# A change to a kernel

A Trainium2 kernel in Tile. Each change is traced through the code before it is run; then its result is given, and at the end why.

## The inputs

From the reference program:

~~~python
D_MODEL = 1024
BATCH = 1
SEQ = 512
DEPTH = 2
HEAD_DIM = 64
ROPE_DIM = HEAD_DIM // 4
ROPE_THETA = 500000.0
Q_BLOCK = 128
FOX_HEADS = D_MODEL // (2 * HEAD_DIM)
NSA_HEADS = D_MODEL // (2 * HEAD_DIM)
NSA_KV_GROUPS = 2
NSA_HPG = NSA_HEADS // NSA_KV_GROUPS
CMP_BLOCK = 32
CMP_STRIDE = 16
CMP_HIDDEN = 2 * HEAD_DIM
SLC_BLOCK = 64
SLC_TOPK = 16
WINDOW = 512
DIFF_HEADS = D_MODEL // (2 * HEAD_DIM)
MEM_TOKENS = 256
MEM_HEADS = 4
D_FF = 256 * math.ceil(8 * D_MODEL / 3 / 256)
N_EVEN = (DEPTH + 1) // 2
N_ODD = DEPTH // 2
RMS_EPS = 1e-6
FOX_W = FOX_HEADS * HEAD_DIM
NSA_W = NSA_HEADS * HEAD_DIM
NSA_KV_W = NSA_KV_GROUPS * HEAD_DIM
EVEN_SPLITS = (FOX_W, FOX_W, FOX_W, FOX_HEADS, NSA_W) + (NSA_KV_W,) * 6 + (3 * NSA_HEADS,)
EVEN_IN = sum(EVEN_SPLITS)
MIX_W = FOX_W + NSA_W
DIFF_QK_W = DIFF_HEADS * 2 * HEAD_DIM
DIFF_V_W = DIFF_HEADS * 2 * HEAD_DIM
ODD_IN = 2 * DIFF_QK_W + DIFF_V_W
MEM_W = MEM_HEADS * HEAD_DIM
~~~

The reference program's inputs, by name, type and shape:

~~~text
x: float32 [1, 512, 1024]
mem: float32 [1, 256, 1024]
positions: int32 [1, 512]
sandwich_g: float32 [2, 6, 1024]
mem_norm_g: float32 [2, 1024]
ev_w_in: float32 [1, 1024, 2848]
ev_fox_fbias: float32 [1, 8]
ev_cmp_pos_k: float32 [1, 32, 64]
ev_cmp_w1_k: float32 [1, 2048, 128]
ev_cmp_w2_k: float32 [1, 128, 64]
ev_cmp_pos_v: float32 [1, 32, 64]
ev_cmp_w1_v: float32 [1, 2048, 128]
ev_cmp_w2_v: float32 [1, 128, 64]
ev_w_out: float32 [1, 1024, 1024]
od_w_in: float32 [1, 1024, 3072]
od_lambda: float32 [1, 4, 64]
od_subln_g: float32 [1, 128]
od_w_out: float32 [1, 1024, 1024]
ca_wq: float32 [2, 1024, 256]
ca_wk: float32 [2, 1024, 256]
ca_wv: float32 [2, 1024, 256]
ca_wo: float32 [2, 256, 1024]
ffn_wg: float32 [2, 1024, 2816]
ffn_wu: float32 [2, 1024, 2816]
ffn_wd: float32 [2, 2816, 1024]
~~~

## The kernel

This version passes the check below. Parts that the changes do not touch are left out, as marked.

~~~python
import heapq
import math
from contextlib import ExitStack
import numpy as np
import concourse.bass as bass
import concourse.tile as tile
from concourse import mybir
from concourse.masks import make_identity
from concourse._compat import with_exitstack
F32 = mybir.dt.float32
F32R = mybir.dt.float32r
I32 = mybir.dt.int32
# ... lines 13 to 15 left out
PSUM = bass.MemoryType.PSUM
P = 128
T = 512
NT = T // P
D = 1024
KO = D // P
H = 8
DH = 64
# ... lines 24 to 26 left out
MEM = 256
NMB = MEM // P
NC_CMP = 31
# ... lines 30 to 45 stand in the diff
    backs = []
    for front, back in parts:
        front()
        backs.append(back)
        if len(backs) > n:
            backs.pop(0)()
        yield
    for b in backs:
        b()
    yield
def drain(g):
    for _ in g:
        pass
# ... lines 59 to 74 left out
        self.ops, self.seen, self.tags, self.caps, self.rows = [], {}, {}, {}, {}
# ... lines 76 to 78 left out
    def tile(self, pool, shape, dtype, tag, bufs):
        t = pool.tile(shape, dtype, tag=tag, name=tag, bufs=bufs)
        self.tags[t[:].tensor.name] = tag
        self.caps[tag] = bufs
        self.rows[t[:].tensor.name] = t[:].ap[0][0]
        return t
    def region(self, ap):
        dims = list(ap.ap)
        step, np_ = dims[0]
        row = self.rows.get(ap.tensor.name, step)
# ... lines 89 to 108 left out
            if ap.space == bass.MemoryType.DRAM and not str(ap.tensor.name).startswith("xsave"):
# ... lines 110 to 112 left out
                op["tiles"].add(name)
# ... lines 114 to 134 left out
        for _, k in list(ap.ap)[1:]:
# ... lines 136 to 170 left out
        ops = self.ops
# ... lines 172 to 179 left out
        for _ in range(self.ROUNDS):
# ... lines 181 to 188 left out
        self.span, self.at, self.fin, out = best[:4]
        return out
    def backward(self, run):
        span, at, fin, out, reuse = run
        ops, n = self.ops, len(self.ops)
# ... lines 194 to 201 left out
        ready = {e: [] for e in engines}
# ... lines 203 to 234 left out
        ops, eng, succ = self.ops, self.eng, self.succ
# ... lines 236 to 239 left out
            for t in o["tiles"]:
# ... lines 241 to 251 left out
            for t in o["tiles"]:
                start.setdefault(t, i)
                final[t] = i
        last = {}
        ready = {e: [] for e in ("tensor", "vector", "scalar", "gpsimd", "sync")}
# ... lines 257 to 260 left out
        at, ends = [0.0] * n, [0.0] * n
# ... lines 262 to 265 left out
            want = [t for t in ops[i]["tiles"] if t not in held]
# ... lines 267 to 318 left out
                    for t in ops[i]["tiles"]:
# ... lines 320 to 373 left out
class Trunk:
    def __init__(self, ctx, tc, a, out):
# ... lines 376 to 378 left out
        self.ps = ctx.enter_context(tc.tile_pool(name="ps", bufs=1, space=PSUM))
        self.pool_lo = False
        self.banks = {"mm": 2, "s": 3, "t": 2, "o": 1}
    def bank(self, tag):
        return self.nc.tile(self.ps, [P, 512], F32, "ps_" + tag, self.banks[tag])
    def tile(self, shape, dtype, tag, bufs=1):
        return self.nc.tile(self.sb, shape, dtype, tag, bufs)
    def mm(self, ps, L, R, first, last):
        (lh, ll), (rh, rl) = L, R
        mmul = self.nc.tensor.matmul
        mmul(ps, lh, rh, start=first, stop=False)
# ... lines 390 to 396 stand in the diff
        for dst, src in pieces:
            nc.sync.dma_start(dst(raw), src)
        if where is None:
            hi, lo = [self.tile([P, 1024], F32R, "w" + k, 4) for k in ("hi", "lo")]
        else:
            hi, lo = where()
        nc.scalar.activation(hi[:, :n], raw[:, :n], AF.Copy)
        (nc.gpsimd if self.pool_lo else nc.vector).tensor_sub(lo[:, :n], raw[:, :n], hi[:, :n].bitcast(F32))
        return hi, lo
    def w_cols(self, w, c0, nko, cols, ko0, where=None):
        src = w.rearrange("(ko p) c -> p ko c", p=P)[:, ko0:ko0 + nko, c0:c0 + cols]
        n = nko * cols
        hl = self.wunit([(lambda r: r[:, :n].rearrange("p (k c) -> p k c", c=cols), src)], n, where)
        return [t[:, :n].rearrange("p (k c) -> p k c", c=cols) for t in hl]
    def w_group(self, w, c0, cols, where=None):
        per = 1024 // cols
        units = [self.w_cols(w, c0, min(per, KO - k), cols, k, where) for k in range(0, KO, per)]
        return lambda ko: tuple(t[:, ko % per, :] for t in units[ko // per])
    def w_rows(self, w, c0, cols, k0, k1):
        per = 1024 // cols
        units = [self.w_cols(w, c0, min(per, k1 - k), cols, k) for k in range(k0, k1, per)]
        return lambda ko: tuple(t[:, (ko - k0) % per, :] for t in units[(ko - k0) // per])
    def split(self, hi, lo, src, scale=None):
        nc = self.nc
        if scale is None:
            nc.scalar.activation(hi, src, AF.Copy)
            nc.vector.tensor_sub(lo, src, hi.bitcast(F32))
        else:
            nc.scalar.activation(hi, src, AF.Copy, scale=scale)
            nc.vector.scalar_tensor_tensor(lo, src, scale, hi.bitcast(F32), op0=ALU.mult, op1=ALU.subtract)
    def gain(self, row):
        g = self.unit(F32)
        self.nc.sync.dma_start(g, row.to_broadcast([P, D]))
        return g
    def ptile(self, dtype=F32):
        return self.tile([P, 512], dtype, "p", 6)
    def qtile(self, dtype=F32):
        return self.tile([P, 512], dtype, "q", 4)
    def col(self, n=1, tag="c", bufs=16):
        return self.tile([P, n], F32, f"{tag}{n}", bufs)
# ... lines 437 to 443 left out
    def norm_T(self, src, g, dst, tb, ring="t"):
# ... lines 445 to 454 left out
    def hT_tiles(self):
        return [self.tile([P, KO, T], F32R, f"hT{k}") for k in ("hi", "lo")]
    def post_norm(self, ys, g, x, tb):
        nc = self.nc
        r = self.rstd(ys)
        for i in range(2):
            s = slice(i * 512, (i + 1) * 512)
            h = ys[i] if ys[i].space != PSUM else self.qtile()
            nc.vector.scalar_tensor_tensor(h, ys[i], r, g[:, s], op0=ALU.mult, op1=ALU.mult)
            (nc.vector if i else nc.gpsimd).tensor_add(x[tb][:, s], x[tb][:, s], h)
# ... lines 465 to 472 stand in the diff
        wf = self.w_group(w, c0, P)
        ps = self.bank("mm")
        for ko in range(KO):
            self.mm(ps, wf(ko), (hT[0][:, ko, :], hT[1][:, ko, :]), ko == 0, ko == KO - 1)
        return ps
    def proj_tok(self, wf, cols, hT, tb, tag="mm", ko=range(KO)):
        ps = self.bank(tag)
        s = slice(tb * P, (tb + 1) * P)
        for k in ko:
            self.mm(ps[:, :cols], (hT[0][:, k, s], hT[1][:, k, s]), wf(k), k == ko[0], k == ko[-1])
        return ps
    def rope(self, t, nh, tb, wid=DH):
# ... lines 485 to 494 left out
    def softmax_rows(self, sps, W, qb):
        nc = self.nc
        e, c = self.ptile(), self.col(4)
        mn, sm, r = [c[:, i:i + 1] for i in range(3)]
        nc.vector.tensor_tensor_reduce(e[:, :W], sps[:, :W], self.mask[:, 512 - W:512], op0=ALU.add, op1=ALU.min,
                                       scale=1.0, scalar=3.0e38, accum_out=mn)
# ... lines 501 to 528 stand in the diff
                                compare_op=ALU.is_ge, fill=BIG, base=0, channel_multiplier=1)
        pos_i = self.tile([P, NT], I32, "pos_i")
# ... lines 531 to 569 left out
        self.junk = self.tile([P, 512], F32, "junk")
# ... lines 571 to 574 left out
    def mem_kv(self, l, box):
# ... lines 576 to 578 left out
        units = []
        for k0 in range(0, KO, 2):
# ... lines 581 to 584 left out
        wf = lambda ko: tuple(t[:, ko % 2, :] for t in units[ko // 2])
        kT = self.unit().rearrange("p (i c m) -> p i c m", i=2, c=2)
        V = self.unit().rearrange("p (i b c) -> p i b c", i=2, b=2)
        box += [kT, V]
        for mb in range(NMB):
# ... lines 590 to 599 left out
            pt = self.bank("mm")
            for c in range(2):
                nc.tensor.transpose(pt[:, c * P:(c + 1) * P], t[:, c * P:(c + 1) * P], self.ident)
            s = slice(mb * P, (mb + 1) * P)
            self.split(kT[:, 0, :, s], kT[:, 1, :, s], pt[:, :MEM].rearrange("p (c m) -> p c m", m=P))
            yield
# ... lines 606 to 614 stand in the diff
        ch = [self.unit().rearrange("p (k c) -> p k c", c=P) for _ in range(2)]
        self.norm_T(self.xhalves(x, tb), c["g"][1], ch, 0)
        yield
        ps = self.proj_tok(c["wq"], MEM, ch, 0, "s")
        t = self.qtile()
        nc.scalar.activation(t[:, :MEM], ps[:, :MEM], AF.Copy, scale=-0.125)
        pt = self.bank("t")
# ... lines 622 to 627 left out
        for j in range(2):
# ... lines 629 to 636 left out
            for k in range(2):
                s = slice(k * MEM, (k + 1) * MEM)
                nc.scalar.activation(e[:, s], sps[:, s], AF.Exp, bias=mn[:, k:k + 1], scale=-1.0,
                                     accum_out=sm[:, k:k + 1])
            nc.vector.reciprocal(r, sm)
            for k in range(2):
                s = slice(k * MEM, (k + 1) * MEM)
# ... lines 644 to 657 stand in the diff
                s = slice(n * P, (n + 1) * P)
                hc = slice(h * DH, (h + 1) * DH)
                self.mm(ops[:DH, h * P:(h + 1) * P], (V[:, 0, mb, hc], V[:, 1, mb, hc]), (PT[0][:, s], PT[1][:, s]),
                        mb == 0, mb == NMB - 1)
        st = self.ptile()
# ... lines 663 to 676 left out
        yield
        if c["hT"] is None:
# ... lines 679 to 690 stand in the diff
            for tb in range(NT):
# ... lines 692 to 722 stand in the diff
        groups[-1].append(NCH - 1)
# ... lines 724 to 740 left out
        where = self.pt_tiles
# ... lines 742 to 773 left out
    def mixer0(self, x0):
        nc, a = self.nc, self.a
        w = a["ev_w_in"][0]
        wr = w.rearrange("(ko p) c -> p ko c", p=P)
# ... lines 778 to 784 stand in the diff
            v = lambda r, nk=nk: r[:, :nk * 288].rearrange("p (k c) -> p k c", c=288)
            hl = self.wunit([(lambda r, v=v: v(r)[:, :, 0:128], wr[:, k0:k0 + nk, 2440:2568]),
                             (lambda r, v=v: v(r)[:, :, 128:280], wr[:, k0:k0 + nk, 2696:2848]),
                             (lambda r, v=v: v(r)[:, :, 280:288], wr[:, k0:k0 + nk, 1536:1544])], nk * 288)
            units.append([v(t) for t in hl])
        wf = lambda ko: tuple(t[:, ko % 3, :] for t in units[ko // 3])
        self.norm_T(self.xhalves(x0, 0), g, hT, 0)
        for tb in range(NT):
            if tb < 3:
# ... lines 794 to 801 stand in the diff
            v = lambda r: r.rearrange("p (k c) -> p k c", c=512)
            hl = self.wunit([(lambda r, v=v: v(r)[:, :, 0:384], wr[:, k0:k0 + 2, 2056:2440]),
                             (lambda r, v=v: v(r)[:, :, 384:512], wr[:, k0:k0 + 2, 2568:2696])], 1024)
# ... lines 805 to 807 left out
        for tb in range(NT):
# ... lines 809 to 813 left out
            def back(t=t, tb=tb):
                pt = self.bank("mm")
# ... lines 816 to 825 stand in the diff
        gates = self.tile([P, NT, 24], F32, "gates")
# ... lines 827 to 841 stand in the diff
            q, k = slot(), slot()
            fox[p] = q, k
            self.split(q[:, 0:512], q[:, 512:1024], self.proj_T(w, p * P, hT), -0.125)
            yield
            self.split(k[:, 0:512], k[:, 512:1024], self.proj_T(w, 512 + p * P, hT))
            yield
        def fox_units(p):
# ... lines 849 to 856 stand in the diff
                        W = (qb + 1) * P
                        qs = slice(qb * P, W)
                        sps = self.bank("s")
                        self.mm(sps[:, :W], (q[b, qs], q[b, 512 + qb * P:512 + W]),
                                (k[b, 0:W], k[b, 512:512 + W]), True, False)
                        nc.tensor.matmul(sps[:, :W], augq[ar, h // 4, qs], augk[ar, h // 4, 0:W],
                                         start=False, stop=True)
# ... lines 864 to 919 stand in the diff
                nc.vector.tensor_tensor(e3, s3, cmask[:, qb, :][:, None, :].to_broadcast([P, 4, 32]), op=ALU.add)
                mn, sm, r = self.col(4), self.col(4), self.col(4)
                nc.vector.tensor_reduce(mn, e3, axis=AX.X, op=ALU.min)
                nc.vector.tensor_tensor(e3, mn[:, :, None].to_broadcast([P, 4, 32]), e3, op=ALU.subtract)
# ... lines 924 to 932 stand in the diff
                pt = self.bank("t")
# ... lines 934 to 995 stand in the diff
        nc.gpsimd.memset(m, 0.0)
        for qb in range(NT):
            nc.gpsimd.affine_select(out=m[:, qb, :], in_=m[:, qb, :], pattern=[[-16, 32]], compare_op=ALU.is_ge,
                                    fill=BIG, base=qb * P - 31, channel_multiplier=1)
# ... lines 1000 to 1004 left out
    def forget(self, lg):
# ... lines 1006 to 1037 left out
        for tb in range(NT):
# ... lines 1039 to 1047 left out
                nc.sync.dma_start(aug[0][i::32, f, :].bitcast(F32), cn[4 * f:4 * f + 4, i, :].bitcast(F32))
                nc.sync.dma_start(aug[1][2 + i::32, f, :].bitcast(F32), cc[4 * f:4 * f + 4, i, :].bitcast(F32))
# ... lines 1050 to 1058 stand in the diff
            pt = self.bank("t")
            nc.tensor.transpose(pt[:, 0:16], pos[0:16, :], self.ident[0:16, 0:16])
            Y = [t[:, :544].rearrange("p (r c) -> p r c", c=68) for t in self.pt_tiles()]
# ... lines 1062 to 1092 left out
                nc.sync.dma_start(w2[:, c, :], a[f"ev_cmp_w2_{kind}"][0])
            ps = self.bank("o")
# ... lines 1095 to 1110 stand in the diff
        slot = self.unit
        nlam, subg = self.lam()
        g = None
        box = {}
# ... lines 1115 to 1121 stand in the diff
            self.split(v[0][:, tb, :], v[1][:, tb, :], ps[:, :256])
        def proj_qk(hp, wf, tb, i):
            t2 = box[hp][1 + i]
            ps = self.proj_tok(wf, 256, hT, tb)
            t = self.qtile()
            nc.scalar.activation(t[:, :256], ps[:, :256], AF.Copy, scale=(-0.125, 1.0)[i])
            self.rope(t[:, :256], 4, tb)
            def back():
# ... lines 1130 to 1137 stand in the diff
        wv = lambda hp: self.w_group(w, 2048 + hp * 256, 256)
        wqk = lambda hp, i: self.w_group(w, i * 1024 + hp * 256, 256)
        def proj(hp):
            load(hp)
            wf = wv(hp)
            for tb in range(NT):
                proj_v(hp, wf, tb)
                yield
            for i in range(2):
                wf = wqk(hp, i)
                for tb in range(NT):
                    proj_qk(hp, wf, tb, i)
                    yield
            late.pop()()
        late = []
        first = None
        for tb in blocks:
# ... lines 1155 to 1165 left out
        proj_qk(0, first[1], NT - 1, 0)
        wf = wqk(0, 1)
        for tb in range(NT):
# ... lines 1169 to 1237 stand in the diff
        subg = self.tile([P, 1], F32, "subg")
        nc.sync.dma_start(subg, a["od_subln_g"].rearrange("o p -> p o"))
        nc.vector.tensor_scalar(subg, subg, 1.0 - LAM_INIT, None, op0=ALU.mult)
# ... lines 1241 to 1244 left out
        pv = pr[:, 0:128].rearrange("p (a d) -> p a d", d=DH)
        nc.vector.tensor_mul(pv, lv[:, :, 0, :], lv[:, :, 1, :])
        nc.vector.tensor_reduce(s, pv, axis=AX.X, op=ALU.add)
# ... lines 1248 to 1250 left out
        return nlam, subg
    def run(self):
        nc, a, tc = self.nc, self.a, self.tc
# ... lines 1254 to 1264 stand in the diff
    def load_x(self, src):
        x = [self.xtile() for _ in range(NT)]
        for tb in range(NT):
            self.nc.sync.dma_start(x[tb], src[tb * P:(tb + 1) * P, :])
        return x
# ... lines 1270 to 1276 left out
def kernel(**inputs):
# ... lines 1278 to 1284 left out
    for name in _INS:
        a = _np.ascontiguousarray(inputs[name])
        arrays[f"in_{name}_dram"] = a
        args.append(nc.dram_tensor(f"in_{name}_dram", a.shape, _mybir.dt.from_np(a.dtype), kind="ExternalInput").ap())
    for i, (shape, dtype) in enumerate(_OUTS):
        dt = _mybir.dt.from_np(_np.dtype(dtype))
        args.append(nc.dram_tensor(f"out_{i}_dram", shape, dt, kind="ExternalOutput").ap())
# ... lines 1292 to 1296 left out
~~~

## The check

Each version is built for the chip and then run in the instruction-level simulator with its race detector on. The run must end, and the outputs must be finite and agree with the reference within bounds. A version can fail by a data race, a semaphore race, a deadlock, NaN or inf, wrong values, a read of memory that it has not written, or a refusal by the build. The simulator fills memory that was never written with NaN and refuses most reads of bytes that still belong to an earlier tile. Tile gives a tile its slot at its first write; tiles of one tag take their slots in the order in which the code first writes them, while other ready work may be reordered; a deadlock over slots is found when the kernel is built.

## Change 1, to the kernel above

~~~diff
--- before.py
+++ after.py
@@ -30,16 +30,20 @@
 BIG = 1.0e30
 EPS = 1e-6
 LAM_INIT = 0.8 - 0.6 * math.exp(-0.3 * 1)
-PTS = 384
 SKEW = 3
-KA = 4
+CHAIN_O = "o"
+KA = 6
+ROWS = slice(0, DH), slice(DH, P)
+FILL0, FILL1, STAGE, LATE = 0.0, 1.0, 1.0, 32
 def weave(*streams):
-    live = [[g, 0, n] for g, n in streams]
+    merge(*[(g, [(i + 0.5) / n for i in range(n)]) for g, n in streams])
+def merge(*streams):
+    live = [[g, list(at)] for g, at in streams]
     while live:
-        k = min(range(len(live)), key=lambda i: (live[i][1] + 0.5) / live[i][2])
+        k = min(range(len(live)), key=lambda i: live[i][1][0] if live[i][1] else math.inf)
         try:
             next(live[k][0])
-            live[k][1] += 1
+            del live[k][1][:1]
         except StopIteration:
             live.pop(k)
 def skew(parts, n):
@@ -390,7 +394,7 @@
         mmul(ps, lh, rl, start=False, stop=False)
         mmul(ps, ll, rh, start=False, stop=last)
     def unit(self, dtype=F32R):
-        return self.tile([P, 1024], dtype, "u", 14)
+        return self.tile([P, 1024], dtype, "u", 16)
     def wunit(self, pieces, n, where=None):
         nc = self.nc
         raw = self.tile([P, 1024], F32, "raw", 3)
@@ -465,8 +469,7 @@
     def xtile(self):
         return self.tile([P, D], F32, "x", 4)
     def oS_tiles(self):
-        pairs = [self.xtile() for _ in range(KO // 2)]
-        return [pairs[k // 2][:, k % 2 * T:(k % 2 + 1) * T] for k in range(KO)]
+        return [self.xtile().rearrange("p (b c) -> p b c", b=NT) for _ in range(KO // 2)]
     def xhalves(self, x, tb):
         return [x[tb][:, 0:512], x[tb][:, 512:1024]]
     def proj_T(self, w, c0, hT):
@@ -501,28 +504,38 @@
         nc.scalar.activation(e[:, :W], e[:, :W], AF.Exp, bias=mn, scale=-1.0, accum_out=sm)
         nc.vector.reciprocal(r, sm)
         return e, r
+    def pt_tile(self):
+        return self.tile([P, 1024], F32R, "pt", 4)
     def pt_tiles(self):
-        return [self.tile([P, 3 * PTS + 512], F32R, "pt", 4) for _ in range(2)]
-    def put_PT(self, e, qb, PT):
-        nk = qb + 1
+        return [self.pt_tile(), self.pt_tile()]
+    def put_PT(self, e, qb):
+        n = (qb + 1) * P
         pt = self.bank("t")
-        for kb in range(nk):
+        for kb in range(qb + 1):
             self.nc.tensor.transpose(pt[:, kb * P:(kb + 1) * P], e[:, kb * P:(kb + 1) * P], self.ident)
-        src = pt[:, :nk * P].rearrange("p (a b) -> p a b", b=P)
-        dst = [t.rearrange("p (a b) -> p a b", b=P)[:, qb:qb + 3 * qb + 1:3, :] for t in PT]
-        self.split(dst[0], dst[1], src)
-    def PV(self, ops, PT, V, first, last):
-        for kb in range(4):
-            s = slice(kb * PTS + kb * P, kb * PTS + 512)
-            self.mm(ops[:, kb * P:512], V(kb), (PT[0][:, s], PT[1][:, s]), first and kb == 0, last and kb == 3)
+        t = self.pt_tile()
+        self.split(t[:, 0:n], t[:, 512:512 + n], pt[:, 0:n])
+        return lambda kb: (t[:, kb * P:(kb + 1) * P], t[:, 512 + kb * P:512 + (kb + 1) * P])
+    def PV(self, o, PV, first, last):
+        for i, ((hi, lo), v) in enumerate(PV):
+            both = v.rearrange("p e d -> p (e d)")
+            end = last and i == len(PV) - 1
+            self.nc.tensor.matmul(o, hi, both, start=first and i == 0, stop=False)
+            if end:
+                self.nc.tensor.matmul(o, lo, both, start=False, stop=True)
+            else:
+                self.nc.tensor.matmul(o[:, :DH], lo, v[:, 0, :], start=False, stop=False)
+    def add_parts(self, ops, dst):
+        v = ops.rearrange("p (n e d) -> p n e d", e=2, d=DH)
+        t = self.qtile()[:, 0:256].rearrange("p (n d) -> p n d", d=DH)
+        self.nc.scalar.activation(t, v[:, :, 1, :], AF.Copy)
+        self.nc.vector.tensor_tensor(dst, v[:, :, 0, :], t, op=ALU.add)
     def consts(self):
         nc, a = self.nc, self.a
         self.ident = self.tile([P, P], F32, "ident")
         make_identity(nc, self.ident)
         self.mhalf = self.tile([P, 4], F32, "mhalf")
         nc.gpsimd.memset(self.mhalf, -0.5)
-        self.ones = self.tile([P, P], F32, "ones")
-        nc.gpsimd.memset(self.ones, 1.0)
         self.mask = self.tile([P, 512], F32, "mask")
         nc.gpsimd.memset(self.mask, 0.0)
         nc.gpsimd.affine_select(out=self.mask[:, 384:512], in_=self.mask[:, 384:512], pattern=[[-1, P]],
@@ -606,9 +619,18 @@
     def chain(self, tb, c):
         nc, x = self.nc, c["x"]
         kT, V = c["mkv"]
+        nk = KO - KA
+        pt = self.bank("o")
+        for k in range(KA, KO):
+            nc.tensor.transpose(pt[:, (k - KA) * P:(k - KA + 1) * P], c["oS"][k // 2][:, tb, k % 2 * P:(k % 2 + 1) * P],
+                                self.ident)
+        oT = self.qtile(F32R).rearrange("p (i k q) -> p i k q", i=2, k=nk)
+        self.split(oT[:, 0], oT[:, 1], pt[:, :nk * P].rearrange("p (k q) -> p k q", k=nk), c["scale"])
         ys = [c["y"][tb][:, i * 512:(i + 1) * 512] for i in range(2)]
         for i in range(2):
-            ps = self.proj_tok(c["w"][i], 512, c["oT"], tb, ko=range(KA, KO))
+            ps = self.bank("mm")
+            for k in range(nk):
+                self.mm(ps, (oT[:, 0, k], oT[:, 1, k]), tuple(t[:, k, :] for t in c["w"][i]), k == 0, k == nk - 1)
             nc.vector.tensor_add(ys[i], ps, ys[i])
         self.post_norm(ys, c["g"][0], x, tb)
         yield
@@ -644,14 +666,14 @@
                 nc.gpsimd.tensor_scalar(e[:, s], e[:, s], r[:, k:k + 1], 1.0, op0=ALU.mult, op1=ALU.mult)
             es.append(e)
         yield
-        PT = [self.unit() for _ in range(2)]
+        PT = self.pt_tiles()
         for k in range(2):
             pt = self.bank("t")
             for i in range(4):
                 nc.tensor.transpose(pt[:, i * P:(i + 1) * P], es[k][:, i * P:(i + 1) * P], self.ident)
             s = slice(k * 512, (k + 1) * 512)
             self.split(PT[0][:, s], PT[1][:, s], pt)
-        ops = self.bank("o")
+        ops = self.bank(CHAIN_O)
         for h in range(4):
             for mb in range(NMB):
                 n = (h % 2) * 4 + (h // 2) * 2 + mb
@@ -679,12 +701,15 @@
             c["hT"] = self.hT_tiles()
         self.norm_T(self.xhalves(x, tb), c["g"][3], c["hT"], tb)
         yield
-    def first_heads(self, w, oS, c):
+    def first_heads(self, w, c):
         nc = self.nc
-        oT = c["oT"] = self.hT_tiles()
+        oT = self.hT_tiles()
         for k in range(KA):
-            self.split(oT[0][:, k, :], oT[1][:, k, :], oS[k])
-        yield
+            pt = self.bank("mm")
+            for qb in range(NT):
+                nc.tensor.transpose(pt[:, qb * P:(qb + 1) * P], c["oS"][k // 2][:, qb, k % 2 * P:(k % 2 + 1) * P], self.ident)
+            self.split(oT[0][:, k, :], oT[1][:, k, :], pt, c["scale"])
+            yield
         c["y"] = [self.xtile(), self.xtile(), self.unit(F32), self.unit(F32)]
         for i in range(2):
             wf = self.w_rows(w, i * 512, 512, 0, KA)
@@ -692,31 +717,33 @@
                 ps = self.proj_tok(wf, 512, oT, tb, ko=range(KA))
                 nc.scalar.activation(c["y"][tb][:, i * 512:(i + 1) * 512], ps, AF.Copy)
                 yield
-    def after_mixer(self, l, w, oS, x_src, c):
-        nc, a = self.nc, self.a
-        c.update(hT=None)
-        oT = c["oT"]
-        for k in range(KA, KO):
-            self.split(oT[0][:, k, :], oT[1][:, k, :], oS[k])
-        x = c["x"] = self.load_x(x_src)
-        g = c["g"] = [self.gain(a["sandwich_g"][l, i:i + 1, :]) for i in (1, 2)]
-        self.pool_lo = False
-        where = self.pt_tiles
-        c["w"] = [self.w_rows(w, i * 512, 512, KA, KO) for i in range(2)]
-        c["wq"] = self.w_group(a["ca_wq"][l], 0, MEM, where)
-        chains = []
-        for step in range(11):
-            for ch in chains:
-                next(ch, None)
-            if step < NT:
-                chains.append(self.chain(step, c))
-                next(chains[-1])
-            if step == 1:
-                g += [self.gain(a["sandwich_g"][l, i:i + 1, :]) for i in (3, 4)]
-            if step == 3:
-                c["wo"] = [self.w_cols(a["ca_wo"][l], 0, 1, 1024, k) for k in range(2)]
-        self.pool_lo = False
-        return x, c["hT"]
+    def last_heads(self, l, w, units, n, c, x_src, fill):
+        a = self.a
+        lead = SKEW if n > 2 else 1
+        step = 8.0 / n
+        def before():
+            yield from fill
+            yield from self.first_heads(w, c)
+            g = c["g"] = [self.gain(a["sandwich_g"][l, i:i + 1, :]) for i in (1, 2)]
+            c["w"] = [self.w_cols(w, i * 512, KO - KA, 512, KA) for i in range(2)]
+            c["wq"] = self.w_group(a["ca_wq"][l], 0, MEM)
+        def block(tb):
+            if tb == 0:
+                c["x"] = []
+            x = self.xtile()
+            self.nc.sync.dma_start(x, x_src[tb * P:(tb + 1) * P, :])
+            c["x"].append(x)
+            yield from self.chain(tb, c)
+        def rest():
+            c["wo"] = [self.w_cols(a["ca_wo"][l], 0, 1, 1024, k) for k in range(2)]
+            c["g"] += [self.gain(a["sandwich_g"][l, i:i + 1, :]) for i in (3, 4)]
+            yield
+        ready = [step * min(n * (tb + 1) - 1 + lead, 4 * n) + 0.25 for tb in range(NT)]
+        merge((skew(units, lead), [step * i for i in range(4 * n + 1)]),
+              (before(), [FILL0 + FILL1 * i for i in range(21)]),
+              (rest(), [ready[3] + 0.1]),
+              *[(block(tb), [max(ready[tb], LATE + tb) + STAGE * s if s < 5 else max(ready[tb] + STAGE * s, LATE + tb + STAGE * s, ready[3] + 0.2 if s > 4 else 0) for s in range(9)]) for tb in range(NT)])
+        return c["x"], c["hT"]
     def ffn(self, l, x, hT):
         nc, a = self.nc, self.a
         groups = [list(range(c, min(c + 3, NCH))) for c in range(0, NCH - 1, 3)]
@@ -778,7 +805,7 @@
         slot = self.unit
         hT = self.hT_tiles()
         g = self.gain(a["sandwich_g"][0, 0:1, :])
-        Vsw = [slot().rearrange("p (b c) -> p b c", c=256) for _ in range(2)]
+        Vsw = [slot().rearrange("p (b s e d) -> p b s e d", b=2, s=4, e=2) for _ in range(2)]
         lg = self.tile([P, NT, 32], F32, "lg")
         units = []
         for k0, nk in ((0, 3), (3, 3), (6, 2)):
@@ -794,8 +821,10 @@
                 self.norm_T(self.xhalves(x0, tb + 1), g, hT, tb + 1)
             ps = self.proj_tok(wf, 288, hT, tb)
             nc.scalar.activation(lg[:, tb, :], ps[:, 256:288], AF.Copy)
-            self.split(Vsw[0][:, tb, :], Vsw[1][:, tb, :], ps[:, 0:256])
-        kT = [slot(), slot()]
+            v = Vsw[tb // 2][:, tb % 2]
+            self.split(v[:, :, 0, :], v[:, :, 1, :], ps[:, 0:256].rearrange("p (s d) -> p s d", d=DH))
+        kT = [slot().rearrange("p (r t) -> p r t", r=2) for _ in range(2)]
+        kL = slot().rearrange("p (r t) -> p r t", r=2)
         zst = [slot(), slot()]
         wu = []
         for k0 in range(0, KO, 2):
@@ -816,10 +845,17 @@
                 for j in range(4):
                     nc.tensor.transpose(pt[:, j * P:(j + 1) * P], t[:, j * P:(j + 1) * P], self.ident)
                 hi, lo = slice(tb * P, (tb + 1) * P), slice(512 + tb * P, 512 + (tb + 1) * P)
-                for j, dst in enumerate(zst + kT):
+                kp = pt[:, 256:512].rearrange("p (r t) -> p r t", r=2)
+                for j, dst in enumerate(zst):
                     nc.scalar.activation(dst[:, hi], pt[:, j * P:(j + 1) * P], AF.Copy)
-                for j, dst in enumerate(zst + kT):
+                for gq in range(2):
+                    for half in range(2):
+                        nc.scalar.activation(kT[gq][ROWS[half], :, hi], kp[ROWS[gq]], AF.Copy)
+                for j, dst in enumerate(zst):
                     nc.vector.tensor_sub(dst[:, lo], pt[:, j * P:(j + 1) * P], dst[:, hi].bitcast(F32))
+                for gq in range(2):
+                    b = ROWS[gq]
+                    nc.vector.tensor_sub(kL[b, :, hi], kp[b], kT[gq][b, :, hi].bitcast(F32))
             late.append(back)
             if tb:
                 late.pop(0)()
@@ -827,15 +863,14 @@
         nc.scalar.activation(gates, lg[:, :, 0:24], AF.Tanh, scale=0.5)
         nc.vector.tensor_scalar(gates, gates, 0.5, 0.5, op0=ALU.mult, op1=ALU.add)
         augq, augk = self.forget(lg)
-        Vf = [[slot(), slot()] for _ in range(2)]
-        Vfv = [[t.rearrange("p (b c) -> p b c", c=512) for t in v] for v in Vf]
+        Vf = [slot().rearrange("p (h e d) -> p h e d", h=H, e=2) for _ in range(NT)]
         wf = self.w_group(w, 1024, 512)
         for tb in range(NT):
             ps = self.proj_tok(wf, 512, hT, tb)
             if late:
                 late.pop()()
-            self.split(Vfv[0][tb // 2][:, tb % 2, :], Vfv[1][tb // 2][:, tb % 2, :], ps)
-        kcBD, vc4 = self.compress(zst)
+            self.split(Vf[tb][:, :, 0, :], Vf[tb][:, :, 1, :], ps.rearrange("p (h d) -> p h d", d=DH))
+        kcT, kcL, vc4 = self.compress(zst)
         oS = self.oS_tiles()
         fox, nq, pc = {}, {}, {}
         def fox_proj(p):
@@ -849,8 +884,8 @@
             q, k = fox.pop(p)
             for j in range(2):
                 h = 2 * p + j
-                b = slice(j * DH, (j + 1) * DH)
-                PT = []
+                b = ROWS[j]
+                acc = []
                 ar = slice(32 * (h % 4), 32 * (h % 4) + 4)
                 for qb in range(NT):
                     def front(qb=qb, h=h, b=b, ar=ar, st=(st := {})):
@@ -864,56 +899,49 @@
                         e, r = self.softmax_rows(sps, W, qb)
                         nc.gpsimd.tensor_scalar(e[:, :W], e[:, :W], r, 1.0, op0=ALU.mult, op1=ALU.mult)
                         st["e"] = e
-                    def back(qb=qb, h=h, b=b, st=st, PT=PT):
+                    def back(qb=qb, h=h, st=st, acc=acc):
+                        PT = self.put_PT(st["e"], qb)
                         if qb == 0:
-                            PT += self.pt_tiles()
-                        self.put_PT(st["e"], qb, PT)
+                            acc.append(self.bank("o"))
+                        self.PV(acc[0][:, qb * P:(qb + 1) * P], [(PT(kb), Vf[kb][:, h]) for kb in range(qb + 1)], True, True)
                         if qb == 3:
-                            ops = self.bank("o")
-                            V = lambda kb: tuple(Vfv[i][kb // 2][:, kb % 2, h * DH:(h + 1) * DH] for i in range(2))
-                            self.PV(ops[:DH], PT, V, True, True)
-                            nc.scalar.activation(oS[p][b], ops[:DH], AF.Copy)
+                            self.add_parts(acc[0], oS[h // 4][:, :, h % 4 * DH:(h % 4 + 1) * DH])
                     yield front, back
         def nsa_q(gr):
-            qT = nq[gr] = [slot(), slot()]
-            units = []
-            for k0 in range(0, KO, 4):
-                v = lambda r: r.rearrange("p (k c) -> p k c", c=256)
-                hl = self.wunit([(lambda r, v=v, i=i: v(r)[:, :, i * P:(i + 1) * P],
-                                  wr[:, k0:k0 + 4, 1544 + i * 256 + gr * P:1544 + i * 256 + (gr + 1) * P])
-                                 for i in range(2)], 1024)
-                units.append([v(t) for t in hl])
-            wf = lambda ko: tuple(t[:, ko % 4, :] for t in units[ko // 4])
+            qT = nq[gr] = [slot().rearrange("p (i t) -> p i t", i=2) for _ in range(2)]
+            wf = self.w_group(w, 1544 + gr * 256, 256)
             for tb in range(NT):
                 ps = self.proj_tok(wf, 256, hT, tb)
                 t = self.qtile()
-                nc.scalar.activation(t[:, :256].rearrange("p (m g d) -> p g m d", g=2, d=DH),
-                                     ps[:, :256].rearrange("p (g m d) -> p g m d", g=2, d=DH), AF.Copy, scale=-0.125)
+                nc.scalar.activation(t[:, :256], ps[:, :256], AF.Copy, scale=-0.125)
                 self.rope(t[:, :256], 4, tb)
                 def back(t=t, tb=tb):
                     pt = self.bank("mm")
                     for j in range(2):
                         nc.tensor.transpose(pt[:, j * P:(j + 1) * P], t[:, j * P:(j + 1) * P], self.ident)
-                    hi, lo = slice(tb * P, (tb + 1) * P), slice(512 + tb * P, 512 + (tb + 1) * P)
-                    for j in range(2):
-                        nc.scalar.activation(qT[j][:, hi], pt[:, j * P:(j + 1) * P], AF.Copy)
-                    for j in range(2):
-                        nc.vector.tensor_sub(qT[j][:, lo], pt[:, j * P:(j + 1) * P], qT[j][:, hi].bitcast(F32))
+                    s = slice(tb * P, (tb + 1) * P)
+                    pv = pt[:, :256].rearrange("p (i q) -> p i q", i=2)
+                    for m in range(2):
+                        nc.scalar.activation(qT[m][ROWS[gr], :, s], pv[ROWS[m]], AF.Copy)
+                    for m in range(2):
+                        nc.vector.tensor_sub(qT[m][ROWS[1 - gr], :, s], pv[ROWS[m]], qT[m][ROWS[gr], :, s].bitcast(F32))
                 if late:
                     late.pop()()
                 late.append(back)
                 if tb == NT - 1:
                     late.pop()()
                 yield
+        def scores(ps, q, gr, hi, lo):
+            nc.tensor.matmul(ps, q, hi, start=True, stop=False)
+            nc.tensor.matmul(ps, q[ROWS[gr]], lo[ROWS[gr]], start=False, stop=True)
         def nsa_cmp(gr):
             qT, pcT = nq[gr], slot()
             pc[gr] = pcT
             for qb in range(NT):
                 qs, ql = slice(qb * P, (qb + 1) * P), slice(512 + qb * P, 512 + (qb + 1) * P)
                 sps = self.bank("s")
-                for j in range(2):
-                    self.mm(sps[:, j * 64:(j + 1) * 64], (qT[j][:, qs], qT[j][:, ql]),
-                            (kcBD[:, 0, :], kcBD[:, 1, :]), True, True)
+                for j in range(4):
+                    scores(sps[:, j * 32:(j + 1) * 32], qT[j % 2][:, j // 2, qs], gr, kcT[:, gr, :], kcL)
                 e = self.ptile()
                 ev, e3 = e[:, 0:P], e[:, 0:P].rearrange("p (h c) -> p h c", c=32)
                 s3 = sps[:, 0:P].rearrange("p (h c) -> p h c", c=32)
@@ -924,9 +952,8 @@
                 nc.scalar.activation(ev, ev, AF.Exp)
                 nc.vector.tensor_reduce(sm, e3, axis=AX.X, op=ALU.add)
                 nc.vector.reciprocal(r, sm)
-                gv = gates[:, qb, :].rearrange("p (g m b) -> p m g b", g=2, b=3)[:, 2 * gr:2 * gr + 2, :, 0]
-                rv = r.rearrange("p (m g) -> p m g", g=2)
-                nc.vector.tensor_mul(rv, rv, gv)
+                gv = gates[:, qb, :].rearrange("p (h b) -> p h b", b=3)[:, 4 * gr:4 * gr + 4, 0]
+                nc.vector.tensor_mul(r, r, gv)
                 if qb == 0:
                     nc.vector.tensor_scalar(r, r, self.rvalid, None, op0=ALU.mult)
                 nc.vector.tensor_tensor(e3, e3, r[:, :, None].to_broadcast([P, 4, 32]), op=ALU.mult)
@@ -934,62 +961,51 @@
                 nc.tensor.transpose(pt[:, 0:P], ev, self.ident)
                 self.split(pcT[:, qs], pcT[:, ql], pt[:, 0:P])
                 yield
-        def nsa_units(gr, m):
-            qT = nq[gr]
-            for gq in range(2):
-                h = 4 * gq + 2 * gr + m
-                b = slice(gq * DH, (gq + 1) * DH)
-                acc = []
+        def nsa_units(gr, order, dst):
+            qT, pcT = nq[gr], pc[gr]
+            acc = []
+            for n, (j, qb) in enumerate(order):
                 for br in range(2):
-                    PT = []
-                    for qb in range(NT):
-                        def front(qb=qb, h=h, b=b, br=br, st=(st := {})):
-                            W = (qb + 1) * P
-                            sps = self.bank("s")
-                            self.mm(sps[:, :W], (qT[m][b, qb * P:W], qT[m][b, 512 + qb * P:512 + W]),
-                                    (kT[br][b, 0:W], kT[br][b, 512:512 + W]), True, True)
-                            e, r = self.softmax_rows(sps, W, qb)
-                            nc.gpsimd.tensor_scalar(e[:, :W], e[:, :W], r,
-                                                    gates[:, qb, 3 * h + 1 + br:3 * h + 2 + br],
-                                                    op0=ALU.mult, op1=ALU.mult)
-                            st["e"] = e
-                        def back(qb=qb, h=h, b=b, br=br, gq=gq, st=st, PT=PT, acc=acc):
-                            if qb == 0:
-                                PT += self.pt_tiles()
-                            self.put_PT(st["e"], qb, PT)
-                            if qb < 3:
-                                return
-                            if br == 0:
-                                acc.append(self.bank("o"))
-                            ops = acc[0]
-                            vs = slice(br * P + gq * DH, br * P + (gq + 1) * DH)
-                            V = lambda kb: (Vsw[0][:, kb, vs], Vsw[1][:, kb, vs])
-                            self.PV(ops[:DH], PT, V, br == 0, False)
-                            if br == 0:
-                                return
-                            cr = slice(32 * (2 * m + gq), 32 * (2 * m + gq) + 32)
-                            pcT = pc[gr]
-                            self.mm(ops[:DH], (vc4[cr, 0, b], vc4[cr, 1, b]), (pcT[cr, 0:512], pcT[cr, 512:1024]),
-                                    False, True)
-                            nc.scalar.activation(oS[4 + h // 2][(h % 2) * DH:(h % 2 + 1) * DH], ops[:DH], AF.Copy)
-                        yield front, back
+                    def front(qb=qb, j=j, br=br, st=(st := {})):
+                        W = (qb + 1) * P
+                        h = 4 * gr + j
+                        sps = self.bank("s")
+                        scores(sps[:, :W], qT[j % 2][:, j // 2, qb * P:W], gr, kT[gr][:, br, 0:W], kL[:, br, 0:W])
+                        e, r = self.softmax_rows(sps, W, qb)
+                        nc.gpsimd.tensor_scalar(e[:, :W], e[:, :W], r, gates[:, qb, 3 * h + 1 + br:3 * h + 2 + br],
+                                                op0=ALU.mult, op1=ALU.mult)
+                        st["e"] = e
+                    def back(qb=qb, j=j, br=br, st=st, n=n):
+                        PT = self.put_PT(st["e"], qb)
+                        if n % 4 == 0 and br == 0:
+                            acc.append(self.bank("o"))
+                        o = acc[-1][:, n % 4 * P:(n % 4 + 1) * P]
+                        pairs = [(PT(kb), Vsw[kb // 2][:, kb % 2, 2 * br + gr]) for kb in range(qb + 1)]
+                        if br:
+                            cr = slice(32 * j, 32 * j + 32)
+                            pairs.append(([pcT[cr, k + qb * P:k + (qb + 1) * P] for k in (0, 512)], vc4[cr, gr]))
+                        self.PV(o, pairs, br == 0, br == 1)
+                        if n % 4 == 3 and br:
+                            self.add_parts(acc[-1], dst(n // 4))
+                    yield front, back
         cmask = self.cmask()
         drain(fox_proj(0))
         mkv = []
         for p in range(3):
             weave((skew(fox_units(p), SKEW), 9), (fox_proj(p + 1), 2))
         weave((skew(fox_units(3), SKEW), 9), (nsa_q(0), 4))
-        weave((skew(nsa_units(0, 0), SKEW), 17), (nsa_cmp(0), 17), (nsa_q(1), 8))
-        weave((skew(nsa_units(0, 1), SKEW), 17), (nsa_cmp(1), 17))
-        def tail():
-            yield from nsa_units(1, 0)
-            yield from nsa_units(1, 1)
-        c = dict(mkv=mkv)
-        def fill():
+        drain(nsa_cmp(0))
+        heads = [(j, qb) for j in range(4) for qb in range(NT)]
+        blocks = [(j, qb) for qb in range(NT) for j in range(4)]
+        def queries():
+            yield from nsa_q(1)
+            yield from nsa_cmp(1)
             yield from self.mem_kv(0, mkv)
-            yield from self.first_heads(a["ev_w_out"][0], oS, c)
-        weave((skew(tail(), SKEW), 33), (fill(), 15))
-        return oS, c
+        by_head = nsa_units(0, heads, lambda n: oS[2][:, :, n * DH:(n + 1) * DH])
+        weave((skew(by_head, SKEW), 33), (queries(), 14))
+        c = dict(mkv=mkv, hT=None, oS=oS, scale=None)
+        by_block = nsa_units(1, blocks, lambda n: oS[3][:, n, :].rearrange("p (j d) -> p j d", d=DH))
+        return self.last_heads(0, a["ev_w_out"][0], by_block, 8, c, a["x"][0], iter(()))
     def cmask(self):
         nc = self.nc
         m = self.tile([P, NT, 32], F32, "cmask")
@@ -1050,9 +1066,9 @@
         return aug
     def compress(self, z2):
         nc, a = self.nc, self.a
-        kcBD = self.tile([P, 2, 64], F32R, "kcBD")
-        vc4 = self.tile([P, 2, P], F32R, "vc4")
-        nc.gpsimd.memset(kcBD.bitcast(F32), 0.0)
+        kcT = self.tile([P, 2, 32], F32R, "kcT")
+        kcL = self.tile([P, 32], F32R, "kcL")
+        vc4 = self.tile([P, 2, 2, DH], F32R, "vc4")
         for i, kind in enumerate("kv"):
             pos = self.qtile()[:, 0:P]
             nc.sync.dma_start(pos[0:16, :], a[f"ev_cmp_pos_{kind}"][0].rearrange("(m o) d -> m (o d)", o=2))
@@ -1095,16 +1111,17 @@
             if kind == "k":
                 nc.tensor.matmul(ps[:, 0:66], w2.rearrange("p a b -> p (a b)"), gl, start=True, stop=True)
                 for gq, c0 in ((0, 0), (1, 34)):
-                    b = slice(gq * DH, (gq + 1) * DH)
-                    self.split(kcBD[b, 0, gq * 32:(gq + 1) * 32], kcBD[b, 1, gq * 32:(gq + 1) * 32], ps[b, c0:c0 + 32])
+                    b = ROWS[gq]
+                    nc.scalar.activation(kcT[:, gq, :], ps[:, c0:c0 + 32], AF.Copy)
+                    nc.vector.tensor_sub(kcL[b], ps[b, c0:c0 + 32], kcT[b, gq, :].bitcast(F32))
             else:
                 g4 = self.qtile()[:, 0:256].rearrange("p (a b c) -> p a b c", a=2, b=4)
                 for gq, c0 in ((0, 0), (1, 34)):
                     nc.vector.tensor_copy(g4[:, gq], gl[:, None, c0:c0 + 32].to_broadcast([P, 4, 32]))
                     nc.tensor.matmul(ps[:, gq * DH:(gq + 1) * DH], g4[:, gq].rearrange("p a b -> p (a b)"), w2[:, 0, :],
                                      start=True, stop=True)
-                self.split(vc4[:, 0, :], vc4[:, 1, :], ps[:, 0:P])
-        return kcBD, vc4
+                self.split(vc4[:, :, 0, :], vc4[:, :, 1, :], ps[:, 0:P].rearrange("p (g d) -> p g d", d=DH))
+        return kcT, kcL, vc4
     def mixer1(self, x, blocks):
         nc, a = self.nc, self.a
         w = a["od_w_in"][0]
@@ -1115,7 +1132,7 @@
         def load(hp):
             box[hp] = [slot().rearrange("p (b c) -> p b c", c=256) for _ in range(2)], \
                 [slot().rearrange("p (h q) -> p h q", q=512) for _ in range(2)], \
-                [slot().rearrange("p (h q) -> p h q", q=512) for _ in range(2)]
+                [slot().rearrange("p (h q) -> p h q", q=512) for _ in range(3)]
         def proj_v(hp, wf, tb):
             v = box[hp][0]
             ps = self.proj_tok(wf, 256, hT, tb)
@@ -1130,8 +1147,14 @@
                 pt = self.bank("mm")
                 for j in range(2):
                     nc.tensor.transpose(pt[:, j * P:(j + 1) * P], t[:, j * P:(j + 1) * P], self.ident)
-                s = (slice(None), slice(None), slice(tb * P, (tb + 1) * P))
-                self.split(t2[0][s], t2[1][s], pt[:, :256].rearrange("p (h q) -> p h q", q=P))
+                s = slice(tb * P, (tb + 1) * P)
+                pv = pt[:, :256].rearrange("p (h q) -> p h q", q=P)
+                for m in range(2):
+                    for r in (m, 1 - m) if i else (m,):
+                        nc.scalar.activation(t2[m][ROWS[r], :, s], pv[ROWS[m]], AF.Copy)
+                for m in range(2):
+                    lo = t2[2][ROWS[m], :, s] if i else t2[m][ROWS[1 - m], :, s]
+                    nc.vector.tensor_sub(lo, pv[ROWS[m]], t2[m][ROWS[m], :, s].bitcast(F32))
             while late:
                 late.pop()()
             late.append(back)
@@ -1169,69 +1192,54 @@
             proj_qk(0, wf, tb, 1)
         late.pop()()
         oS = self.oS_tiles()
-        def subln(h, ops):
-            sq, ot, dg = self.qtile(), self.qtile(), self.qtile()
-            nc.scalar.activation(sq, ops, AF.Square, scale=1.0 / math.sqrt(128.0))
-            nc.scalar.activation(ot, ops, AF.Copy, scale=subg)
-            yield
-            mps = self.bank("t")
-            for qb in range(NT):
-                nc.tensor.matmul(mps[:, 2 * qb:2 * qb + 2], sq[:, qb * P:(qb + 1) * P], self.ones[:, 0:2],
-                                 start=True, stop=True)
-            r, r2 = self.col(4), self.col(4)
-            nc.vector.tensor_scalar(r, mps[:, 0:8:2], EPS, None, op0=ALU.add)
-            nc.gpsimd.tensor_tensor(r2, r, self.mhalf, op=ALU.pow)
-            for qb in range(NT):
-                nc.gpsimd.tensor_scalar(dg[:, qb * P:(qb + 1) * P], self.ident, r2[:, qb:qb + 1], 1.0,
-                                        op0=ALU.mult, op1=ALU.mult)
-            yield
-            rps = self.bank("t")
-            nc.tensor.matmul(rps, self.ones, dg, start=True, stop=True)
-            nc.vector.tensor_mul(oS[h], ot, rps)
-        tails = []
-        def units(hp):
+        def subln(ops, dst):
+            n = len(dst)
+            ms, r, t = self.col(4), self.col(4), self.qtile()
+            for i in range(n):
+                nc.scalar.activation(self.junk[:, 0:P], ops[:, i * P:(i + 1) * P], AF.Square, scale=1.0 / math.sqrt(128.0),
+                                     accum_out=ms[:, i:i + 1])
+            nc.vector.tensor_copy(t[:, :n * P], ops[:, :n * P])
+            nc.vector.tensor_scalar(ms[:, :n], ms[:, :n], EPS, None, op0=ALU.add)
+            nc.gpsimd.tensor_tensor(r[:, :n], ms[:, :n], self.mhalf[:, :n], op=ALU.pow)
+            for i, d in enumerate(dst):
+                nc.gpsimd.tensor_scalar(d, t[:, i * P:(i + 1) * P], r[:, i:i + 1], 1.0, op0=ALU.mult, op1=ALU.mult)
+        def units(hp, order, width, dst):
             v, q, k = box.pop(hp)
-            for j in range(2):
-                h = 2 * hp + j
-                PT = []
-                for qb in range(NT):
-                    def front(qb=qb, j=j, st=(st := {})):
-                        W = (qb + 1) * P
-                        er = []
-                        for half in range(2):
-                            b = slice(half * DH, (half + 1) * DH)
-                            sps = self.bank("s")
-                            self.mm(sps[:, :W], (q[0][b, j, qb * P:W], q[1][b, j, qb * P:W]),
-                                    (k[0][b, j, 0:W], k[1][b, j, 0:W]), True, True)
-                            er.append(self.softmax_rows(sps, W, qb))
-                        (e1, r1), (e2, r2) = er
-                        nc.gpsimd.tensor_scalar(e2[:, :W], e2[:, :W], r2, nlam, op0=ALU.mult, op1=ALU.mult)
-                        nc.vector.scalar_tensor_tensor(e1[:, :W], e1[:, :W], r1, e2[:, :W], op0=ALU.mult, op1=ALU.add)
-                        st["e"] = e1
-                    def back(qb=qb, j=j, h=h, st=st, PT=PT):
-                        if qb == 0:
-                            PT += self.pt_tiles()
-                        self.put_PT(st["e"], qb, PT)
-                        for t in tails:
-                            next(t, None)
-                        if qb == 3:
-                            ops = self.bank("o")
-                            V = lambda kb: (v[0][:, kb, j * P:(j + 1) * P], v[1][:, kb, j * P:(j + 1) * P])
-                            self.PV(ops, PT, V, True, True)
-                            tails.append(subln(h, ops))
-                            next(tails[-1])
-                    yield front, back
+            acc = []
+            for n, (j, qb) in enumerate(order):
+                def front(qb=qb, j=j, st=(st := {})):
+                    W = (qb + 1) * P
+                    er = []
+                    for m in range(2):
+                        sps = self.bank("s")
+                        qm = q[m][:, j, qb * P:W]
+                        nc.tensor.matmul(sps[:, :W], qm, k[m][:, j, 0:W], start=True, stop=False)
+                        nc.tensor.matmul(sps[:, :W], qm[ROWS[m]], k[2][ROWS[m], j, 0:W], start=False, stop=True)
+                        er.append(self.softmax_rows(sps, W, qb))
+                    (e1, r1), (e2, r2) = er
+                    nc.gpsimd.tensor_scalar(e2[:, :W], e2[:, :W], r2, nlam, op0=ALU.mult, op1=ALU.mult)
+                    nc.vector.scalar_tensor_tensor(e1[:, :W], e1[:, :W], r1, e2[:, :W], op0=ALU.mult, op1=ALU.add)
+                    st["e"] = e1
+                def back(qb=qb, j=j, n=n, st=st):
+                    PT = self.put_PT(st["e"], qb)
+                    i = n % width
+                    if i == 0:
+                        acc.append(self.bank("o"))
+                    for kb in range(qb + 1):
+                        self.mm(acc[-1][:, i * P:(i + 1) * P], PT(kb), [t[:, kb, j * P:(j + 1) * P] for t in v],
+                                kb == 0, kb == qb)
+                    if i == width - 1:
+                        subln(acc[-1], dst(n // width))
+                yield front, back
         mkv = []
+        heads = [(j, qb) for j in range(2) for qb in range(NT)]
         for hp in range(3):
-            weave((skew(units(hp), 1), 9), (proj(hp + 1), 12))
-        c = dict(mkv=mkv)
-        def fill():
-            yield from self.mem_kv(1, mkv)
-            yield from self.first_heads(a["od_w_out"][0], oS, c)
-        weave((skew(units(3), 1), 9), (fill(), 15))
-        for t in tails:
-            drain(t)
-        return oS, c
+            by_head = units(hp, heads, 4, lambda n, hp=hp: [oS[hp][:, qb, n * P:(n + 1) * P] for qb in range(NT)])
+            weave((skew(by_head, 1), 9), (proj(hp + 1), 12))
+        c = dict(mkv=mkv, hT=None, oS=oS, scale=subg)
+        by_block = units(3, [(j, qb) for qb in range(NT) for j in range(2)], 2,
+                         lambda n: [oS[3][:, n, j * P:(j + 1) * P] for j in range(2)])
+        return self.last_heads(1, a["od_w_out"][0], by_block, 2, c, self.xsave, self.mem_kv(1, mkv))
     def lam(self):
         nc, a = self.nc, self.a
         nlam = self.tile([P, 1], F32, "nlam")
@@ -1254,11 +1262,9 @@
         x = self.load_x(a["x"][0])
         self.consts()
         self.xsave = tc.nc.dram_tensor("xsave", (T, D), F32, kind="Internal").ap()
-        oS, c = self.mixer0(x)
-        x, hT = self.after_mixer(0, a["ev_w_out"][0], oS, a["x"][0], c)
+        x, hT = self.mixer0(x)
         blocks = self.ffn(0, x, hT)
-        oS, c = self.mixer1(x, blocks)
-        x, hT = self.after_mixer(1, a["od_w_out"][0], oS, self.xsave, c)
+        x, hT = self.mixer1(x, blocks)
         for tb in self.ffn(1, x, hT):
             nc.sync.dma_start(self.out[0, tb * P:(tb + 1) * P, :], x[tb])
         nc.issue(tc)
~~~

### Trace

1. Hunks in order.
- Constants: `KA` 4→6, `PTS` gone, `merge` orders streams by time.
- Tag "u" 14→16.
- `oS`: four "x" tiles [P,4,256], token-major.
- "pt" tiles 1664→1024 columns, one per unit; new `PV`, `add_parts`; `ones` removed.
- `chain`: transposes into bank "o", `oT` in a "q" tile, `PT` on "pt".
- `first_heads` transposes `oS`; `last_heads` replaces `after_mixer`.
- `Vsw`, `Vf`, `kT`, `kL`, `qT`, `kcT`, `kcL`, `vc4` re-laid; `scores`; `nsa_units` by order.
- mixer1: three k units, stacked q, new `subln`, `units`.
- `run` calls.

2. Space. "u" +8192 B; "pt" 4×6656→4×4096 = −10240 B; `ones` −512 B; `kcBD` 512 → `kcT` 256 + `kcL` 128; `vc4` stays 1024. The total shrinks. Does a use of "pt" exceed 1024 columns? `wunit` writes `hi[:, :n]` with n ≤ 1024, `Y` uses `:544`, `put_PT` ends at 512+512. All fit. No printed line still names `self.ones`; `forget` and part of `ffn` are left out.

3. `scores` arithmetic. Transposed block i holds head 2i in rows 0–63 and head 2i+1 in rows 64–127. `qT[m][ROWS[gr], :, s]` gets hi of `pv[ROWS[m]]`, `qT[m][ROWS[1 - gr]]` gets lo. `qT[j % 2][:, j // 2]` is head j (j=3: m=1, i=1). `kT[gq][ROWS[half]]` holds k-hi of group gq in both halves, `kL[b]` its lo in `ROWS[gq]`. First matmul: qhi·khi + qlo·khi; second: qhi·klo. These are the three terms of `mm`. All 128 rows of `qT`, `kT`, `kL` are written for tb 0..3. Mixer1 repeats this with m for gr: k copies to `(m, 1 - m)`, lo to `t2[2][ROWS[m]]`, read as `k[2][ROWS[m], j]`. Indices agree.

4. Operand legality of the shifted subtraction. `tensor_sub(qT[m][ROWS[1 - gr]], pv[ROWS[m]], qT[m][ROWS[gr]]...)` has inputs at different start partitions when m≠gr. The Trainium skill, "VectorE: DVE Perf Modes", states that refusal and hang concern two SBUF inputs; `pv` is PSUM, so one SBUF input remains. `add_parts` copies one half to `t` first, so its add has a single PSUM input. GpSimd in `subln` reads `t`, `ms`, `r`, all SBUF.

5. `kcT[:, gq, :]` reads `ps[:, c0:c0 + 32]` on 128 rows, columns up to 66, all written by `matmul(ps[:, 0:66], ...)`. Are both halves equal? `dma_start(w2[:, c, :], ...w2...[0])` loads the same matrix for each c; the loop header is left out. The removed `kcBD` memset is not needed: both `gq` trips cover `kcT` and `kcL` completely.

6. Written-bits. The Trainium skill, "PSUM — Partial Sum Buffer", states that a start clears the bits of the whole bank, not its data. Fox: qb=0 writes columns 0–127 with start, finishes; qb=1 starts at 128 after that; qb=3 ends at 511. NSA: backs run (n,0),(n,1),(n+1,0), so br=1 accumulates before the next start. `o[:, :DH]` always follows a full-width write of `o`. `nsa_cmp` closes each 32-column group before the next. `add_parts` reads 512 written columns; `subln` with width 2 reads only `ops[:, :n * P]` = 256.

7. Row tiles in one bank. The same page names different row tiles of one tiling mode as colliding. In `scores` a full-array matmul precedes a 64-row one; within a bank the half tile is always `ROWS[gr]` (or `ROWS[m]`, one `sps` per m). The `cr` pair shares one tile, and full-array matmuls of the next n separate different `cr`. No two distinct tiles of one mode are neighbours in a bank.

8. Output mapping. Head h → `oS[h // 4]`, offset `h % 4 * DH`; chunk k reads `oS[k // 2]` at `k % 2 * P`: h=5 is column 320 = oS[1] offset 64. `heads`: n//4=j; `blocks`: n//4=qb, region n%4=j. `Vsw` index `2 * br + gr` equals the former `br * P + gq * DH`. Gate index `4 * gr + j` and `pcT` rows `32 * j` match. `subg` moved into `split(..., c["scale"])`, applied after the transpose where the partition is the head dimension, for k 0–5 and 6–7. `oT` is 2×2×128 = 512 columns.

9. `merge` timing. Layer 0: n=8, 32 parts, 33 calls at times 0..32. Layer 1: 8 parts, 9 calls at 0,4..32. `before`: 6+8 yields plus one call = 15; in layer 1 `mem_kv` adds 6 (former 15 − 9, also 14 − 8), giving 21, equal to `range(21)`, so `c["w"]` exists at time 20. Block tb starts at 32, 33, 34, 35. At the tie at 32 `min` takes the `skew` stream first, so every `oS[3]` write and the last `acc` precede chain 0. The single "o" bank is never requested by a chain inside an open `acc`.

10. Tag "x", 4 slots. oS0–2 are freed by `first_heads`; y0, y1, oS3 take three slots; x0 takes the fourth. x1 needs y0 freed (chain 0 `post_norm`, needs x0); x2 needs y1 (needs x1); x3 needs oS3, freed by chain 3's transposes. Those are written after the x3 DMA but need only "o" and `oS[3]`, so they are ready work. No cycle.

11. Tags "whi"/"wlo", 4 slots: `c["w"]` 2 + `wq` 2 fill them. `rest` writes `wo` at 32.35, before chains 1–3 read `c["w"]`. Can that block? `wo` gets slots after chain 3's first stage (35). That stage needs "o", "q", "mm" tiles written earlier in code: chain 0 stages 0–3 and younger. The printed stages 0–3 do not touch `wo`; the former code created it only after chain 0's fourth step, so its first use is at time ≥ 36. The waiting `wo` copy has no dependant ahead of chain 3, and the order resolves.

12. Tag "u". Fox peak: Vsw 2 + kT 2 + kL 1 + Vf 4 + `aug` 2 + q,k 4 = 15. NSA: 5 + qT 4 + pcT 2 + mkv 2 = 13. `last_heads` layer 0: 5 + 3 + 2 + y 2 + g 2 = 14. Mixer1: 7+7 = 14. All under 16; temporaries in `forget` and `mem_kv` are left out.

13. Weighing. No certain fault was found. Possible ones, ranked: a slot cycle around `wo` or x3 that depends on reordering, then an operand refusal for the partition-shifted or float32r forms, then a row-tile conflict. The riskiest new access is the early `c["wo"]` write against full weight slots; it is closed by the start time `max(ready[tb], LATE + tb)`, which puts chain 3's last read of `c["w"]` at 35, ahead of any `wo` use. The forecast is a pass.

Verdict before the run: it passes the check (chance of passing: 68 in 100).

### Result

The version failed with a data race.

~~~text
PsumBankConflict: PSUM bank conflict (core 0): PE WRITE(ps_o_758) and the earlier PE WRITE(ps_o_758) both use PSUM bank 7, partitions 0-31, and nothing orders them: the earlier instruction is PE instruction #1751 and engine PE is only synchronized with PE instructions through #1731. PSUM collision: two Tensor Engine matmuls from different row tiles (stationary operands at SBUF partitions 0 and 32, tiling mode 32x128) write the same PSUM bank quadrant (partitions 0-127 and 0-127) without ordering. The PE array runs different row tiles of one tiling mode concurrently; on trn2 this is NRT error 1004 (PSUM_COLLISION) at 4 or more fp32 columns per matmul and silently wrong sums at 1-2 columns.
Prior Instruction I-5546 :  PE Matmult out=[dt.float32@ps_o_758_set:[[512, 128], [1, 128]]] in=[dt.float32r@vc4_178_set+128:[[256, 32], [1, 128]], dt.float32r@u_560_set+512:[[1024, 32], [1, 128]]] start_tensor_calc=False stop_tensor_calc=True tile_size=(32, 128) tile_position=(0, 0) 
Current Instruction I-5566 :  PE Matmult out=[dt.float32@ps_o_758_set+128:[[512, 128], [1, 128]]] in=[dt.float32r@vc4_178_set+8320:[[256, 32], [1, 128]], dt.float32r@u_560_set+32768:[[1024, 32], [1, 128]]] start_tensor_calc=False stop_tensor_calc=False tile_size=(32, 128) tile_position=(32, 0) 
~~~

## Trying a fix

Both matmuls write `ps_o_758`, bank 7. I-5546 reads `vc4` at +128, rows 0-31, and writes columns 0-127; I-5566 reads it at +8320 = 32 * 256 + 128, rows 32-63, and writes columns 128-255. They are the `cr` pairs of j=0 and j=1 with `gr` 1. The change's `blocks` order puts four j in one "o" bank; `heads` keeps one. PE #1751 is later than #1731, the last one synchronized. The full-array matmuls between them, which step 7 counted as a separation, supply no completion wait. A repair needs one row tile per bank in block order. Keeping all 128 rows of `pcT` stationary and zeroing the other heads' rows in the moving operand gives that. Head order needs no edit; `scores` keeps one half per bank.

~~~diff
--- before.py
+++ after.py
@@ -962,5 +962,5 @@
                 self.split(pcT[:, qs], pcT[:, ql], pt[:, 0:P])
                 yield
-        def nsa_units(gr, order, dst):
+        def nsa_units(gr, order, dst, cmp_v):
             qT, pcT = nq[gr], pc[gr]
             acc = []
@@ -983,6 +983,6 @@
                         pairs = [(PT(kb), Vsw[kb // 2][:, kb % 2, 2 * br + gr]) for kb in range(qb + 1)]
                         if br:
-                            cr = slice(32 * j, 32 * j + 32)
-                            pairs.append(([pcT[cr, k + qb * P:k + (qb + 1) * P] for k in (0, 512)], vc4[cr, gr]))
+                            cr, v = cmp_v(j)
+                            pairs.append(([pcT[cr, k + qb * P:k + (qb + 1) * P] for k in (0, 512)], v))
                         self.PV(o, pairs, br == 0, br == 1)
                         if n % 4 == 3 and br:
@@ -1002,8 +1002,16 @@
             yield from nsa_cmp(1)
             yield from self.mem_kv(0, mkv)
-        by_head = nsa_units(0, heads, lambda n: oS[2][:, :, n * DH:(n + 1) * DH])
+        by_head = nsa_units(0, heads, lambda n: oS[2][:, :, n * DH:(n + 1) * DH],
+                            lambda j: (slice(32 * j, 32 * j + 32), vc4[32 * j:32 * j + 32, 0]))
         weave((skew(by_head, SKEW), 33), (queries(), 14))
         c = dict(mkv=mkv, hT=None, oS=oS, scale=None)
-        by_block = nsa_units(1, blocks, lambda n: oS[3][:, n, :].rearrange("p (j d) -> p j d", d=DH))
+        vz = slot()
+        nc.gpsimd.memset(vz[:, 0:512].bitcast(F32), 0.0)
+        vd = vz[:, 0:512].rearrange("p (j e d) -> p j e d", j=4, e=2)
+        for j in range(4):
+            cr = slice(32 * j, 32 * j + 32)
+            nc.scalar.activation(vd[cr, j], vc4[cr, 1].bitcast(F32), AF.Copy)
+        by_block = nsa_units(1, blocks, lambda n: oS[3][:, n, :].rearrange("p (j d) -> p j d", d=DH),
+                             lambda j: (slice(0, P), vd[:, j]))
         return self.last_heads(0, a["ev_w_out"][0], by_block, 8, c, a["x"][0], iter(()))
     def cmask(self):
~~~

Every matmul into a block-order "o" bank now spans the full array, so no two row tiles meet there. All 128 rows of `pcT` are written and finite, and the other heads meet exact zeros, so the sums stay the same. The padded operand takes one "u" unit, 15 of 16 at the counted `last_heads` peak, with no new memory. The remaining risks are a changed schedule with a slot cycle, or a second fault later in layer 0 or in layer 1 that the race hid. Chance of passing: 72 in 100.

The patched version passed the check.

The run confirms that the padded operand removes the reported race, and shows no second fault; the patched version was not run on a chip. It cures the fault without adding order: block order stays, and the conflicting 32-row accesses are gone from that bank. It gives up the 32-row compressed-branch matmuls for `gr` 1 and takes a "u" unit, a memset and four copies. The try says that a repair needs one row tile per bank; that is stricter than the rule. Different row tiles may share a bank when the later one waits until the earlier one has completed, and head order for `gr` 1 would also have kept one `cr` per bank, at the price of the block order. Neither was run.

## Why change 1 failed

The rule comes from the message and from the Trainium skill, "PSUM — Partial Sum Buffer": different row tiles must not access one bank at the same time, and software must synchronise them. Before the change each `acc` tile had one `cr`, and the next took the single "o" slot only after evacuation. Harm on a chip is unclear: four 128-row matmuls into the same bank stand between the pair, and their effect was not run.

The trace in hindsight. Step 7 reached the place and closed it wrongly: "full-array matmuls of the next n separate different `cr`. No two distinct tiles of one mode are neighbours in a bank." It took intervening matmuls on the PE queue for ordering, where the page that it cited asks for synchronisation by software.

The printed code showed the case. Step 8 itself noted for `blocks` "region n%4=j", and `acc.append(self.bank("o"))` runs only at `n % 4 == 0 and br == 0`. So `cr` takes partitions 0, 32, 64 and 96 within one tile, with no evacuation until `n % 4 == 3`.

Step 13 ranked this risk last. The slot cycle around `wo` or x3 and the operand refusal that it ranked higher did not occur: the failing version was built, and the patched version passed. The counts in steps 2 and 9 hold.

To carry over. When a change reorders which units share a PSUM tile, list for each tile the start partitions of every matmul with fewer than 128 rows. Two different starts of one tiling mode that write the same 32-partition quadrant of the bank need a real synchronisation between them; other matmuls issued in between did not count as one in this check.
